# A change to a kernel

A Trainium2 kernel in raw Bass. Each change is traced through the code before it is run; then its result is given, and at the end why.

## The inputs

From the reference program:

~~~python
D_MODEL = 1024
BATCH = 1
SEQ = 1024
DEPTH = 1
N_HEADS = 8
HEAD_DIM = 64
ATT_WIDTH = N_HEADS * HEAD_DIM
PATTERNS = ((128, 1), (512, 4), (2048, 16))
SSM_GROUPS = 16
SSM_GROUP_CH = 16
SSM_WIDTH = SSM_GROUPS * SSM_GROUP_CH
SSM_STATE = 64
D_FF = 2048
CONV_W = 3
IN_WIDTH = 3 * ATT_WIDTH + SSM_WIDTH + 2 * D_MODEL
EPS = 1e-6
NEG_INF = -1e30
CHUNK = 128
A_GROUPS = 8
A_WIDTH = 512
A_HEAD = A_WIDTH // A_GROUPS
B_WIDTH = 512
CONV_WIDTH = 3
C_WIDTH = 512
POOL_WINDOWS = (2, 4, 8, 16)
C_GROUP = C_WIDTH // len(POOL_WINDOWS)
IN_TOTAL = 3 * A_WIDTH + 4 * B_WIDTH + 2 * C_WIDTH + 3 * D_MODEL
RMS_EPS = 1e-6
LN_EPS = 1e-5
_first_inputs = second_inputs
_narrow_inputs = second_inputs
_drawn_inputs = setup_inputs
def setup_inputs(seed=0):
    out = dict(first_inputs(seed))
    for name, value in second_inputs(seed + 1).items():
        if name != "x":
            out[name + "_2"] = value
    return out
def setup_inputs(seed=0):
    import zlib
    import numpy as np
    out = dict(_drawn_inputs(seed))
    spreads = {}
    factors = {'g_mix': 8.0,
     'b_gate': 8.0,
     'a_re': 64.0,
     'a_im': 46.8,
     'log_dt': 55.544,
     'b_re': 64.0,
     'b_im': 57.88,
     'c_re': 64.0,
     'c_im': 58.752,
     'b_glu': 8.0,
     'g_ffn': 5.034,
     'b_conv': 7.328}
    for name, (base, spread) in spreads.items():
        noise = np.random.default_rng([zlib.crc32(name.encode()), seed]).standard_normal(out[name].shape)
        drawn = base * np.exp(spread * noise) if base else spread * noise
        out[name] = __import__('jax').numpy.asarray(drawn.astype(out[name].dtype))
    for name, factor in factors.items():
        out[name] = (out[name] * factor).astype(out[name].dtype)
    return out
~~~

## The kernel

This version passes the check below. Parts that the changes do not touch are left out, as marked.

~~~python
from contextlib import ExitStack, contextmanager
import numpy as np
import concourse.bass as bass
from concourse import mybir
ACT = mybir.ActivationFunctionType
ALU = mybir.AluOpType
F32 = mybir.dt.float32
F32R = mybir.dt.float32r
P = 128
T = 1024
D = 1024
KD = D // P
HALF = 512
NB = 256
HEADS, HD = 8, 64
# ... lines 16 to 21 left out
CHUNK = 8
NCH = T // CHUNK
LOGC = 3
FF = 2048
# ... lines 26 to 34 left out
N_US, N_QKV, N_GATE, N_PROJ, N_OUT, N_FFN = 0, 1, 7, 15, 19, 23
N_V2, N_S, N_P, N_WO, N_END = 55, 57, 85, 97, 101
# ... lines 37 to 43 stand in the diff
UNITS = ([(kind, 0, p) for p in range(1, 8) for kind in ("fa", "fv")]
         + [("gate", g, j) for g in range(2) for j in range(4)]
# ... lines 46 to 50 left out
UNIT_OF = {u: n for n, u in enumerate(UNITS)}
# ... lines 52 to 60 left out
PREP_STEPS = 24
# ... lines 62 to 65 left out
def blocks_before(n):
    return min(max(n - N_F, 0), NF) + min(max(n - N_S, 0), NS - NF)
def units_before(n):
# ... lines 69 to 75 stand in the diff
    return sum(KIND[i] == "gate" for i in range(n % 2, n + 1, 2))
ROWS_A = dict(b_ada=48, g_mix=8, b_gate=16, g_ffn=8, b_conv=16, c=8, a_re=8, a_im=8, d_skip=2, b_glu=2,
# ... lines 78 to 85 left out
AHEAD = 3
# ... lines 87 to 92 left out
RAISED = """gate_read qkv_read o_ready proj_read out_read down_read y_ready pv f_ready pt0 sm_ready""".split()
class Steps:
    def __init__(self, eng, sem):
        self.eng, self.sem, self.base, self.n = eng, sem, 0, 0
    def __call__(self, ins):
        ins.then_inc(self.sem, 1)
# ... lines 99 to 123 left out
def build(nc, a, out):
    ctx = ExitStack()
    with ctx:
# ... lines 127 to 131 left out
        act_h = at("act_h", [P, KD, T], 0, F32R)
        act_l = at("act_l", [P, KD, T], 32 * kib, F32R)
# ... lines 134 to 251 left out
        tsum_f = [at("tb12_f", [P, KD // 2, 4, HALF], 96 * kib), at("tb34_f", [P, KD // 2, 4, HALF], two)]
        quads = at("quads", [P, 2, KD, T], 0)
# ... lines 254 to 263 left out
        NT = len(tiles)
        NH = QB
        STAGED = 5
# ... lines 267 to 318 left out
        f_in = (s["u_in"], 16 * CHUNK), (s["s5_load"], 16 * (CHUNK + 2))
# ... lines 320 to 326 left out
        def beyond(sem, count):
            return sem[0], sem[1] + count
        rden_out, rden_in, rden_ready, o_norm = (s["const_in"], 16), (s["h_out"], 16), (s["colt_read"], 1), (s["c_ready"], 6)
        h_top_out, y_back = (s["y_in"], 0), (s["y_in"], 16)
        block_low, block_high, block_sum = (s["staged"], PREP_STEPS + STAGED * HEADS), (s["p_ready"], NT), (s["pt1"], NT // 2)
        block_prod, block_copy, block_step = (s["s_ready"], NT), (s["ptshort"], NT // 2), (s["ptc0"], NT // 2)
        f_first = (s["y_spill"], 64 + 16)
# ... lines 334 to 342 left out
        def weights(name, col, n=NB, row=0, k=KD):
            w = a[name][0]
            return w[row:row + k * P, :].rearrange("(k p) n -> p k n", p=P)[:, :, col]
# ... lines 346 to 353 left out
        def bank_of(n, name):
            i = 4 * (n % 2) + "abed".index(name)
# ... lines 356 to 367 left out
        def block_bank(j, name):
            i = 4 * (j % 2) + "abed".index(name)
# ... lines 370 to 385 stand in the diff
            return h_streams[b][:]
        def first_of(c):
            return tsum_f[0][:, c // 2, 2 * (c % 2), :]
        def second_of(c):
            return tsum_f[0][:, c // 2, 2 * (c % 2) + 1, :]
# ... lines 391 to 428 left out
        def _(sp):
# ... lines 430 to 434 left out
            def ada_part_in(i):
                q, lo, hi = ADA_PARTS[i]
                for m, w in enumerate((ada_shift, ada_scale)):
                    col = slice(m * D + q * NB, m * D + q * NB + NB)
                    sp.dma_start(w[q][:, lo:hi, :], weights("w_ada", col, row=lo * P, k=hi - lo)).then_inc(ada0_in[i], 16)
            def first(k, col):
                sp.dma_start(raw[:, k, :, :], weights("w_in", bass.ds(col, NB))).then_inc(w_in_[k], 16)
            def first_chunks(lo, hi, done):
                sp.dma_start(raw[:, 0, lo:hi, :],
                             weights("w_in", bass.ds(3 * ATT, NB), row=lo * P, k=hi - lo)).then_inc(done, 16)
# ... lines 445 to 453 left out
            for m, name in enumerate(("b_re", "b_im")):
                sp.dma_start(b_in[:, m], a[name][0].rearrange("(t g) n c -> (g n) t c", g=2)).then_inc(s["s5_in"], 16)
            for m, name in enumerate(("c_re", "c_im")):
# ... lines 457 to 460 left out
            sp.dma_start(h_d[0:KD - 2].rearrange("c p t -> p c t"), h_t[:, 0:KD - 2, :]).then_inc(s["h_out"], 16)
# ... lines 462 to 469 stand in the diff
                    sp.wait_ge(s["w_split"], splits_before(n))
# ... lines 471 to 473 left out
                sp.dma_start(raw_of(n)[:, 0:kc, :],
                             weights(name, bass.ds(col, NB), row=row, k=kc)).then_inc(w_in_[k], 16)
# ... lines 476 to 520 left out
            def head(h):
                e, row = h % 2, slice(HD * (h % 2), HD * (h % 2) + HD)
                for half in range(2):
                    dst = slice(HD * half, HD * half + HD)
                    sp.dma_start(q2[dst, e, :].bitcast(F32), qk_d[h // 2, row, :]).then_inc(head_in[e], 16)
# ... lines 526 to 642 left out
            def f_store(p):
                for hl, done in enumerate((s["fh_ready"], s["f_ready"])):
                    sp.wait_ge(done, (AHEAD if hl else 0) + 2 * p + 2)
                    sp.dma_start(f_d[hl, 2 * p:2 * p + 2].rearrange("c p t -> p c t"), r3[:, 2 * hl:2 * hl + 2, :])\
                      .then_inc(f_out[0], 16)
            def f_back(q, hl, dst, tok=slice(0, T)):
                sp.dma_start(dst.bitcast(F32), f_d[hl, 4 * q:4 * q + 4, :, tok].rearrange("c p t -> p c t"))\
                  .then_inc(f_in[q % 2][0], 16)
            for j in range(4):
                load_up(j)
            for n in range(NF):
# ... lines 654 to 657 left out
                if n == NF - 1:
                    sp.wait_ge(*beyond(f_out, 32 * (KD - 1)))
                    for th in range(2):
                        sp.wait_ge(s["prod_done"], NPRE * n + 1 + th)
# ... lines 662 to 666 left out
            sp.wait_ge(s["prod_done"], NPRE * (NF - 1) + 5)
# ... lines 668 to 675 left out
            sp.wait_ge(s["prod_done"], NPRE * NF)
            for b, done in enumerate((f_first[0], f_in[1][0])):
                for hl in range(2):
                    sp.dma_start((act_h, act_l)[hl][:, 4 * b + 1:4 * b + 4:2, :].bitcast(F32),
                                 f_d[hl, 4 + 2 * b:6 + 2 * b].rearrange("c p t -> p c t")).then_inc(done, 16)
# ... lines 681 to 684 left out
            base_d = units_before(N_D)
            sp.wait_ge(s["gemm"], base_d + KD)
            sp.wait_ge(s["x_used"], NF // 2)
            def f_third(c, tok):
                for hl in range(2):
                    sp.dma_start((act_h, act_l)[hl][:, 2 * c:2 * c + 3:2, tok].bitcast(F32),
                                 f_d[hl, 8 + c:10 + c, :, tok].rearrange("c p t -> p c t")).then_inc(f_in[0][0], 16)
# ... lines 692 to 695 left out
            sp.wait_ge(s["gemm"], base_d + 2 * KD)
            f_third(2, slice(HALF, T))
            load_down(11)
            for hl in range(2):
                f_back(3, hl, (in2_h, in2_l)[hl][:])
            for j in range(12, 16):
                load_down(j)
            sp.dma_start(ln_g[:], a["ln_g_2"].partition_broadcast(P).rearrange("p a n -> p (a n)")).then_inc(s["late_in"], 16)
            sp.dma_start(ln_b[:], a["ln_b_2"].partition_broadcast(P).rearrange("p a n -> p (a n)")).then_inc(s["late_in"], 16)
            for h in range(2):
                for c in range(K2):
                    sp.dma_start(bs_row[64 * h:64 * h + 64, c, :],
# ... lines 708 to 725 left out
            def gate_out2(n):
# ... lines 727 to 729 left out
                for cg in range(2):
                    sp.dma_start(gates2_d[c + cg].rearrange("p (h t) -> p h t", h=2),
                                 quads[:, n % 2, 4 * cg:4 * cg + 4:2, HALF:T]).then_inc(g2_out[n % 2], 16)
# ... lines 733 to 735 left out
            def operand_out(x, c, n, rows, done, high, low):
                for hl, count in enumerate((high, low)):
                    sp.wait_ge(s["op_low" if hl else "op_high"], count)
                    sp.dma_start(op_d[x, hl, c:c + n].rearrange("c p t -> p c t"), r3[:, rows[hl]:rows[hl] + n, :]).then_inc(done, 16)
# ... lines 740 to 828 left out
        def _(pool):
# ... lines 830 to 931 left out
            def unit_weights(i):
# ... lines 933 to 937 left out
                if i:
                    pool.wait_ge(s["w7_done"], NPRE * i)
                    pool.wait_ge(s["sum_done"], 4 * i)
                if i == NF:
                    pool.wait_ge(s["gemm"], units_before(N_V2) + 3)
# ... lines 943 to 947 left out
                for o, x in enumerate((sum2[:], w11, sum1[:], w22, w21, w12, w12)):
                    if o == 6:
                        pool.wait_ge(s["w7_done"], NPRE * i + 6)
                        nc.gpsimd.tensor_tensor(w12, w12, sum2[:], ALU.subtract).then_inc(s["sum_done"], 1)
                        pool.wait_ge(s["sum_done"], 4 * i + 4)
                    pool.wait_ge(s["w7_high"], NPRE * i + o + 1)
                    nc.gpsimd.tensor_tensor(w7_l[:, SLOTS[o]], x, w7_h[:, SLOTS[o]].bitcast(F32), ALU.subtract)\
                      .then_inc(s["w7_done"], 1)
            def single_behind(n, m, i, kc):
                pool.wait_ge(s["prod_done"], NPRE * (i - 1) + (5 if m else 2))
                split(n, n % 2, 16 * (n // 2 + 1), None, kc)
# ... lines 959 to 974 stand in the diff
                late_half_first(n)
            for i in range(NF, NS):
# ... lines 977 to 1000 left out
        def _(pe):
# ... lines 1002 to 1355 left out
                        .then_inc(s["gemm"] if th else s["first_half"], 1)
            def seventh(n, o, bank, high, low, first, ready=None):
# ... lines 1358 to 1364 stand in the diff
                                                skip_group_check=True)
                last.then_inc(s["prod_done"], 1)
            def quarter_tokens(x, odd, th):
                return lambda c: x[:, 2 * c + odd, HALF * th:HALF * th + HALF]
            def sums(i, hl):
                return lambda c: tsum[i // 2][:, c, 2 * (i % 2) + hl, :]
# ... lines 1371 to 1376 left out
            def unit(n, early=0):
                fresh = n in (0, NF)
                if n < 2:
                    pe.wait_ge(*((s["v_read"] if n else s["a_read"]), 1))
                elif NF <= n < NF + 2:
# ... lines 1382 to 1384 left out
                seventh(n, 0, "b", sums(1, 0), sums(1, 1), True, 3 if fresh else None)
                if n < 2:
                    pe.wait_ge(*((s["v_read"] if n else s["a_read"]), 1))
                elif NF <= n < NF + 2:
# ... lines 1389 to 1400 left out
                if n in SG_AT:
                    pe.wait_ge(s["sg_read"], SG_AT.index(n) + 1)
                if n in POOL_AT:
                    pe.wait_ge(s["cp_ready"], 2 * POOL_AT.index(n) + 2)
# ... lines 1405 to 1444 left out
            def down_half(dst, q, cg, k, th, rest=None, after={}):
                tok = slice(HALF * th, HALF * th + HALF)
                for c in range(K2):
                    if rest is not None and c == K2 // 2:
                        split_done(rest)
                    high, low = down_operand(q, c, tok)
                    for p, (w, x) in enumerate(((w_h, high), (w_h, low), (w_l, high))):
                        last = nc.tensor.matmul(dst[:, tok], w[:, k, c, P * cg:P * cg + P], x,
                                                start=(c == 0 and p == 0), stop=(c == K2 - 1 and p == 2))
                    if c in after:
# ... lines 1455 to 1465 stand in the diff
                                                skip_group_check=True)
                if o < NPRE - 1:
# ... lines 1468 to 1484 stand in the diff
                block_product(j, 1, "a", block_plain(act_h, 0, 0), block_plain(act_l, 0, 0), True)
                bank_free(6, 8)
                block_product(j, 2, "e", block_sums(0, 0), block_sums(0, 1), True, 2 if fresh else None)
                bank_free(6, 4)
                block_product(j, 3, "d", block_sums(3, 0), block_sums(3, 1), True, 4 if fresh else None)
                pe.wait_ge(*beyond(block_step, 9 * j + 1))
                block_product(j, 4, "b", block_sums(2, 0), block_sums(2, 1), False, 1 if fresh else None)
                pe.wait_ge(*beyond(block_copy, 2 * j + 1))
                block_product(j, 5, "a", block_plain(act_h, 1, 0), block_plain(act_l, 1, 0), False)
                pe.wait_ge(*beyond(block_copy, 2 * j + 2))
                block_product(j, 6, "e", block_plain(act_h, 1, 1), block_plain(act_l, 1, 1), False)
            def plain_quarter(q, units):
                for u in units:
                    n = N_D + 4 * q + u // 2
                    if u % 2 == 0:
                        split_done(n)
                    if u == 0:
                        pe.wait_ge(*beyond(f_in[q % 2], 64))
                    if q == 0 and u < 4:
                        pe.wait_ge(s["c_done"], 3 * (NF - 1 + u // 2))
                        c11_out(NF - 2 + u // 2)
                    else:
                        pe.wait_ge(s["down_read"], AHEAD + 8 * q + u - 3)
                    for th in range(2):
                        last = down_half(slot(u % 4), q, u % 2, n % 2, th)
                    last.then_inc(s["gemm"], 1)
            plain_quarter(0, range(KD))
            for j in range(DB):
                block_unit(j)
            for th in range(2):
                pe.wait_ge(*beyond(f_in[0], 64 + 64 + 32 * th))
                for u in range(2):
                    if th == 0:
                        if u == 0:
                            split_done(N_D + 8)
                        pe.wait_ge(*beyond(block_step, 9 * 2 + 7 + u))
                    last = down_half(slot(u), 2, u, N_D % 2, th)
                    if th:
                        last.then_inc(s["gemm"], 1)
            for u in range(2, 4):
                if u == 2:
                    split_done(N_D + 9)
                pe.wait_ge(*beyond(block_step, 9 * 3 + 7 + u % 2))
# ... lines 1528 to 1534 stand in the diff
            for th in range(2):
                for u in range(4, KD):
                    n = N_D + 12 + u // 2
                    after = {}
                    if th == 0:
                        if u == 4:
                            pe.wait_ge(s["down_read"], AHEAD + 8 * 3 + 1)
# ... lines 1542 to 1545 left out
                    elif u == 4:
                        after[2] = lambda: statistics(acc, SQ_DOWN + 8, slot(0)[:, 0:4], 0)
                    elif u == 5:
# ... lines 1549 to 1554 left out
            def rows_tile(h, b, t, c):
                tok = slice((4 * h + t) * P, (4 * h + t + 1) * P)
                for p, (w, x) in enumerate(((w_h, act_h), (w_h, act_l), (w_l, act_h))):
# ... lines 1558 to 1603 left out
            def branch_product(m, cg):
                dst = slot(2 * (m % 2) + cg)
                for th in range(2):
                    for c in range(K2):
                        high, low = operand(m // 4, c, th)
# ... lines 1609 to 1674 left out
        def _(act):
# ... lines 1676 to 1848 left out
            for c in range(KD):
                act.wait_ge(s["mix_ready"], c + 1)
                A.activation(act_h[:, c, :], mix[:, 0, :], ACT.Copy).then_inc(s["mh_ready"], 1)
# ... lines 1852 to 1880 left out
            def weights_high(i, o):
# ... lines 1882 to 1889 left out
                if i == 0:
                    act.wait_ge(s["gemm"], units_before(N_FFN) + (2 if o < 3 else 4))
                elif i == NF:
                    act.wait_ge(s["gemm"], units_before(N_V2) + (3 if o < 3 else 4))
                else:
                    act.wait_ge(s["prod_done"], NPRE * (i - 1) + o + 1)
                A.activation(w7_h[:, SLOTS[o]], src, ACT.Copy).then_inc(s["w7_high"], 1)
            def part(n, i, func, sem, dst=None):
                if i == 0:
                    act.wait_ge(s["prod_done"], NPRE * n + 6)
# ... lines 1900 to 1902 left out
                    return
                act.wait_ge(s["c_done"], 3 * n + {3: 1, 2: 2, 1: 3}[i])
# ... lines 1905 to 1911 stand in the diff
                if o == 0:
                    act.wait_ge(s["prod_done"], NPRE * n + 2)
                    if n not in (0, 1, NF, NF + 1):
                        act.wait_ge(*released(n - 2))
                    A.activation(quad(n, 0), bank_of(n, "a"), ACT.Copy).then_inc(s["p_copied"], 1)
                else:
                    act.wait_ge(s["prod_done"], NPRE * n + 3)
                    A.activation(quad(n, 3), bank_of(n, "e"), ACT.Copy).then_inc(s["p_copied"], 1)
# ... lines 1920 to 1931 left out
            def f_high(p, cg):
# ... lines 1933 to 1936 left out
                A.activation(r3[:, cg, :].bitcast(F32R), r3[:, 2 + cg, :], ACT.Copy).then_inc(s["fh_ready"], 1)
            for b in range(KD // 2):
                sums_high(0, b)
                if b < 2:
                    act.wait_ge(s["gemm"], units_before(N_FFN) + b + 1)
                    A.activation(r3[:, b, :], slot(b), ACT.Copy).then_inc(s["a_read"], 1)
# ... lines 1943 to 1949 left out
            for n in range(NF):
# ... lines 1951 to 1988 left out
                if kind == "fa":
                    act.wait_ge(*row_free(n))
                    part(n, 0, ACT.Copy, None, r3[:, 0, 0:HALF])
# ... lines 1992 to 1996 left out
                    f_high(p, 1)
                if more:
# ... lines 1999 to 2015 stand in the diff
                    A.activation(block_place(w_h, n, o), x, ACT.Copy).then_inc(block_high[0], 1)
            def block_copies(j):
                if j < 2:
                    act.wait_ge(*beyond(f_out, 32 * KD))
                for i, (bank, place, step) in enumerate((("a", 0, 2), ("e", 3, 5))):
                    act.wait_ge(*beyond(block_prod, (NPRE - 1) * j + 2 + i))
                    if j >= 2:
# ... lines 2023 to 2034 stand in the diff
                A.activation(slot(c % 4)[:, tok] if c else acc[:], h_t[:, c, tok], ACT.Square).then_inc(s["sq_ready"], 1)
            def h_out2(half):
                act.wait_ge(s["down_read"], AHEAD + 24 + (12 if half else 4))
# ... lines 2038 to 2059 left out
            def value_rows(h, t):
                act.wait_ge(s["gemm"], units_before(N_V2) + 2 * h + 2)
# ... lines 2062 to 2075 left out
            def operands_high(x, c, dst, src):
# ... lines 2077 to 2080 left out
                A.activation(r3[:, dst, :].bitcast(F32R), r3[:, src, :], ACT.Copy).then_inc(s["op_high"], 1)
# ... lines 2082 to 2143 left out
        def _(dve):
# ... lines 2145 to 2178 left out
            def norm(before, tok, buf, g, shift, rstd, after={}, first=None, head=None, early=None):
# ... lines 2180 to 2190 left out
                for c in range(KD):
                    dve.wait_ge(s["hi_ready"], before + c + 1)
                    low, src, high = (part(c, x) for x in (act_l[:, c, tok], buf(c), act_h[:, c, tok].bitcast(F32)))
                    if shift is None:
                        ins = v.tensor_tensor(low, src, high, ALU.subtract)
                    else:
                        ins = v.scalar_tensor_tensor(low, src, shift(c), high, ALU.add, ALU.subtract)
# ... lines 2198 to 2227 left out
            def low(c, tok=slice(0, T)):
# ... lines 2229 to 2325 left out
            for x, (p, q, op) in ((xre, (cs, sn, ALU.subtract)), (xim, (sn, cs, ALU.add))):
                step(v.tensor_tensor(wa, p, wd, ALU.mult))
                step(v.tensor_tensor(we, q, wb, ALU.mult))
                ins = v.tensor_tensor(by_state(x)[:, :, 1:NCH], by_state(wa)[:, :, 0:NCH - 1], by_state(we)[:, :, 0:NCH - 1], op)
# ... lines 2330 to 2384 left out
            def ada_chunks(k, chunks):
                part = ada_parts[k % 2][:]
                for c in chunks:
# ... lines 2388 to 2395 left out
                    ins = v.scalar_tensor_tensor(part, w, c_act[:, c:c + 1], part, ALU.mult, ALU.add)
# ... lines 2397 to 2459 left out
            def residual(c, th=None):
# ... lines 2461 to 2464 left out
                else:
                    dve.wait_ge(s["gemm"], units_before(N_OUT) + c + 1)
# ... lines 2467 to 2498 left out
            base_f = units_before(N_FFN)
            sum_step = Steps(dve, s["t_sum"])
            def token_sums(phase, b):
                first, x11, x12, x21, x22 = tsum_f[1], *(tsum_f[0][:, b, i, :] for i in range(4))
                t3, t4 = first[:, b, 1, :], first[:, b, 3, :]
                if phase:
# ... lines 2505 to 2507 left out
                sum_step(v.tensor_tensor(t3, x22, x12, ALU.subtract))
                sum_step(v.tensor_tensor(x12, x12, x11, ALU.subtract))
# ... lines 2510 to 2516 stand in the diff
                if n not in (0, 1, NF, NF + 1):
                    dve.wait_ge(*released(n - 2))
                dve.wait_ge(s["prod_done"], NPRE * n + 2)
# ... lines 2520 to 2526 left out
            def middle(n):
                dve.wait_ge(s["prod_done"], NPRE * n + 5)
# ... lines 2529 to 2536 left out
            def last_sum(n):
                dve.wait_ge(s["prod_done"], NPRE * n + 7)
# ... lines 2539 to 2544 left out
            def times_first(n, row):
                dve.wait_ge(s["prod_done"], NPRE * n + 6)
                x = r3[:, row, 0:HALF]
                v.tensor_tensor(x, x, bank_of(n, "a"), ALU.mult).then_inc(s["c11_dve"], 1)
            def multiplied(n, row, i, last=False):
                dve.wait_ge(s["c_done"], 3 * n + {3: 1, 2: 2, 1: 3}[i])
                if last:
                    times(n, row, i).then_inc(s["x_used"], 1)
                else:
                    step(times(n, row, i))
            def conv_rest(p, cg):
                dve.wait_ge(s["acc_ready"], 2 * p + 2 - cg)
                a, row = r3[:, cg, :], r3[:, 2 + cg, :]
                for j in range(1, CONV):
                    ins = v.scalar_tensor_tensor(row[:, j:T], a[:, 0:T - j], col_b("w_conv", j * (FF // P) + 2 * p + cg), row[:, j:T],
# ... lines 2560 to 2562 left out
                    else:
                        ins.then_inc(s["a_read"], 1)
# ... lines 2565 to 2570 left out
            for n in range(NF):
# ... lines 2572 to 2586 left out
                elif kind == "fa":
# ... lines 2588 to 2605 left out
                if kind == "fv":
                    multiplied(n, 2, 1, last=True)
# ... lines 2608 to 2621 stand in the diff
                        ins.then_inc(s["t_sum"], 1)
                        sum_step.n += 1
                sum_step(v.tensor_tensor(t3, x22, x12, ALU.subtract))
# ... lines 2625 to 2636 stand in the diff
                v.tensor_tensor(less1, w11, w21, ALU.subtract).then_inc(block_sum[0], 1)
                dve.wait_ge(*beyond(block_sum, 4 * j + 1))
                v.tensor_tensor(sum2, sum1, w11, ALU.subtract).then_inc(block_sum[0], 1)
                dve.wait_ge(*beyond(block_sum, 4 * j + 3))
                v.tensor_tensor(less2, w12, sum2, ALU.subtract).then_inc(block_sum[0], 1)
            def block_out(j):
                def done(ins):
# ... lines 2644 to 2656 stand in the diff
                dve.wait_ge(*beyond(block_copy, 2 * j + 2))
                dve.wait_ge(*beyond(block_step, 9 * j + 2))
                done(v.tensor_tensor(block_quad(j, 3), block_quad(j, 2), block_quad(j, 3), ALU.add))
                done(v.tensor_tensor(block_quad(j, 2), block_quad(j, 2), block_bank(j, "d"), ALU.subtract))
                dve.wait_ge(*beyond(block_step, 9 * j + 3))
                onto(3, block_quad(j, 3))
                dve.wait_ge(*beyond(block_step, 9 * j + 4))
# ... lines 2664 to 2679 stand in the diff
                    if u == 0:
                        dve.wait_ge(s["down_read"], AHEAD + 8 * q)
                    v.scalar_tensor_tensor(h_t[:, u, :], slot(u % 4), mod[:, 5 * KD + u:5 * KD + u + 1], h_t[:, u, :],
                                           ALU.mult, ALU.add).then_inc(s["down_read"], 1)
                    if last and u == 1:
                        dve.wait_ge(s["sq_ready"], 13)
                        v.tensor_scalar(acc[:], acc[:], final_sq[:, 0:1], None, ALU.mult).then_inc(s["sq_used"], 1)
                    if last and u >= 1:
                        add_squares(u)
                    if u in behind:
                        behind[u]()
# ... lines 2691 to 2703 left out
            def residual2(u, th):
# ... lines 2705 to 2707 left out
                else:
                    dve.wait_ge(s["gemm"], base_d + 8 * 3 + u + 1)
                v.scalar_tensor_tensor(h_t[:, u, tok], slot(u % 4)[:, tok], mod[:, 5 * KD + u:5 * KD + u + 1], h_t[:, u, tok],
                                       ALU.mult, ALU.add).then_inc(s["down_read"], 1)
            def root_on_diagonal(count, row, cols, d):
                dve.wait_ge(s["std_ready"], count)
                step(v.reciprocal(stat[:, row, cols], stat[:, row - 1, cols]))
                on_diagonal(d, stat[:, row, cols])
            quarter(0, False, behind_first)
# ... lines 2717 to 2723 stand in the diff
            step(v.tensor_scalar(final_sq[:], final_sq[:], RMS_EPS, None, ALU.add))
            quarter(3, True)
# ... lines 2726 to 2741 left out
            dve.wait_ge(s["gemm"], units_before(N_V2))
# ... lines 2743 to 2753 left out
            def normalised_rows(tiles):
# ... lines 2755 to 2758 left out
                for t in tiles:
# ... lines 2760 to 2762 left out
                    ins = v.tensor_tensor(vg[:, t, :], vg[:, t, :], ln_b[:], ALU.add)
                    if t < QB - 1:
                        step(ins)
                    else:
                        ins.then_inc(s["vn_ready"], 1)
# ... lines 2768 to 2808 left out
            def gated_rows(n, row):
                kinds = ("z", "zb", "zc")
                dve.wait_ge(s["c11_act"], n + 1 - units_of(TIMES_FIRST, n))
                for i, (q, count) in enumerate(((0, 0), (3, 1), (2, 2), (1, 3))):
                    if count:
                        dve.wait_ge(s["z_act"], 3 * (units_of(kinds, n) - 1) + count)
                    ins = times(n, row, q)
# ... lines 2816 to 2831 left out
            for n in range(NF, NS):
# ... lines 2833 to 2888 left out
                if kind in ("cg", "bg"):
                    row = 0 if kind == "cg" else 2
# ... lines 2891 to 2946 left out
            for t in range(QB):
                most, rest = slice(0, LAST_C * P), slice(LAST_C * P, D)
                row = o_row[:, t % 2, :]
# ... lines 2950 to 2977 left out
~~~

## The check

Each version is built for the chip and then run in the instruction-level simulator with its race detector on. The run must end, and the outputs must be finite and agree with the reference within bounds. A version can fail by a data race, a semaphore race, a deadlock, NaN or inf, wrong values, a read of memory that it has not written, or a refusal by the build. The simulator fills memory that was never written with NaN and refuses most reads of bytes that still belong to an earlier tile. The race detector takes semaphore waits and drains, with what follows from them, as order. Queue order serves between TensorE's matmuls and transposes, except in the row-tile case below; on another engine it does not order a compute instruction's write after an earlier compute instruction's read, whatever the distance. It also counts as data races, when nothing orders them, two engines on one PSUM bank and 32-partition quadrant, reads included; two matmuls from different row tiles of one tiling mode into one bank and quadrant; and two Pool instructions in which different Q7 cores both read or both write the same 16 partitions, the cores being counted from each operand's start partition. A wait on an engine's compute instruction covers its earlier compute instructions. Most reads of SBUF or PSUM bytes last written under another tensor's name are refused, padding included.

## Change 1, to the kernel above

~~~diff
--- before.py
+++ after.py
@@ -37,7 +37,8 @@
 N_F = N_FFN + 2
 NF = 14
 N_D = N_F + NF
-N_DB, DB = N_D + 4, 4
+DB = 4
+BLOCKS = (*range(N_D + 4, N_D + 8), N_D + 10, N_D + 11)
 NS, NPRE = NF + N_P - N_S, 7
 SLOTS = (4, 5, 6, 0, 1, 2, 3)
 T_ORDER = (2, 0, 1, 3)
@@ -69,7 +70,7 @@
     n -= blocks_before(n)
     return 2 * n if n <= N_PROJ else 30 + 4 * (n - N_PROJ) if n <= N_OUT else 2 * n + 8
 def splits_before(n):
-    return n - blocks_before(n) - min(max(n - N_DB, 0), DB)
+    return n - blocks_before(n) - sum(b < n for b in BLOCKS)
 def units_of(kinds, n):
     return sum(k in kinds for k in KIND[:n + 1])
 def same_side(n):
@@ -370,16 +371,29 @@
             return ps[:, i // 2, HALF * (i % 2):HALF * (i % 2) + HALF]
         def block_quad(j, i):
             return block_quads[j % 2][:, i, :]
-        def block_part(b, k):
-            return 4 * b + 2 * k + 1
-        def block_tokens(hl, i, b):
-            if i < 2:
+        def block_part(group, b, k):
+            return 4 * b + 2 * k + 1 - group
+        def block_home(group, i, b):
+            if group:
+                return 4 * b + (1 if i < 2 else 3), slice(HALF * (i % 2), HALF * (i % 2) + HALF)
+            return 4 * b + 1 if i == 2 else 4 + 2 * b, slice(HALF, T)
+        def block_tokens(hl, group, i, b):
+            if group == 0 and i < 2:
                 return tsum[0][:, 2 * b + i, hl, :]
-            return (act_h, act_l)[hl][:, 4 * b + 1 if i == 2 else 4 + 2 * b, HALF:T]
-        def block_full(i, b):
-            if i < 2:
+            row, tok = block_home(group, i, b)
+            return (act_h, act_l)[hl][:, row, tok]
+        def block_full(group, i, b):
+            if group == 0 and i < 2:
                 return tsum_f[0][:, 2 * b + i, 1, :]
-            return quads[:, 1, 4 * b + 1 if i == 2 else 4 + 2 * b, HALF:T]
+            row, tok = block_home(group, i, b)
+            return quads[:, 1, row, tok]
+        def block_halves(group, b, k):
+            if group == 0:
+                return tsum_f[0][:, 2 * b + k, 0:2, :]
+            row, tok = block_home(group, k, b)
+            return quads[:, 0:2, row, tok]
+        def block_channel(j):
+            return 2 * j if j < DB else 4 + 2 * (j - DB)
         def quad(n, i):
             return quads[:, n % 2, 2 * i, HALF:T]
         def h_stream(b):
@@ -462,8 +476,8 @@
             for sem in [s[n] for n in RAISED] + gate_out:
                 sp.sem_inc(sem, AHEAD)
             def load(n, k, name, col, row=0, kc=KD):
-                if N_DB <= n - 2 < N_DB + DB:
-                    sp.wait_ge(*beyond(block_low, NPRE * (n - 2 - N_DB + 1)))
+                if n - 2 in BLOCKS:
+                    sp.wait_ge(*beyond(block_low, NPRE * (BLOCKS.index(n - 2) + 1)))
                 elif N_F <= n - 2 < N_D or N_S <= n - 2 < N_P:
                     sp.wait_ge(s["w7_done"], NPRE * blocks_before(n - 1))
                 elif N_GATE + 1 < n < N_PROJ + 2:
@@ -959,16 +973,23 @@
             for i in range(NF):
                 unit_weights(i)
             def block_lows(j):
-                n = N_DB + j
+                n = BLOCKS[j]
                 for o, x in enumerate(block_sources(n)):
                     pool.wait_ge(*beyond(block_high, NPRE * j + o + 1))
                     nc.gpsimd.tensor_tensor(block_place(w_l, n, o), x, block_place(w_h, n, o).bitcast(F32), ALU.subtract)\
                       .then_inc(block_low[0], 1)
+            def first_tokens_low():
+                for j, i in enumerate(T_ORDER):
+                    pool.wait_ge(s["t_high"], 24 + j + 1)
+                    nc.gpsimd.tensor_tensor(block_tokens(1, 1, i, 0), block_full(1, i, 0), block_tokens(0, 1, i, 0).bitcast(F32),
+                                            ALU.subtract).then_inc(s["t_low"], 1)
             for j in range(16):
                 if j < 2:
                     single_behind(N_D + j, j, NF, K2)
-                elif N_DB <= N_D + j < N_DB + DB:
-                    block_lows(N_D + j - N_DB)
+                elif N_D + j in BLOCKS:
+                    if N_D + j == BLOCKS[DB]:
+                        first_tokens_low()
+                    block_lows(BLOCKS.index(N_D + j))
                 else:
                     single(N_D + j, K2)
             for n in (N_V2, N_V2 + 1):
@@ -1358,7 +1379,7 @@
                 pe.wait_ge(s["w7_done"], NPRE * n + o + 1)
                 for c in range(KD // 2):
                     if ready is not None:
-                        pe.wait_ge(s["t_low"], (24 if n >= NF else 0) + 4 * c + ready)
+                        pe.wait_ge(s["t_low"], (32 if n >= NF else 0) + 4 * c + ready)
                     for p, (w, x) in enumerate(((w7_h, high), (w7_h, low), (w7_l, high))):
                         last = nc.tensor.matmul(bank_of(n, bank), w[:, SLOTS[o], c, :], x(c),
                                                 start=(first and c == 0 and p == 0), stop=(c == KD // 2 - 1 and p == 2),
@@ -1455,11 +1476,11 @@
                         after[c]()
                 return last
             def block_product(j, o, bank, high, low, first, ready=None):
-                n = N_DB + j
+                n = BLOCKS[j]
                 pe.wait_ge(*beyond(block_low, NPRE * j + o + 1))
                 for b in range(2):
                     if ready is not None:
-                        pe.wait_ge(s["t_low"], 16 + 4 * b + ready)
+                        pe.wait_ge(s["t_low"], 16 + 8 * (j // DB) + 4 * b + ready)
                     for p, (w, x) in enumerate(((w_h, high), (w_h, low), (w_l, high))):
                         last = nc.tensor.matmul(block_bank(j, bank), w[:, n % 2, o, P * b:P * b + P], x(b),
                                                 start=(first and b == 0 and p == 0), stop=(b == 1 and p == 2),
@@ -1468,17 +1489,19 @@
                     last.then_inc(block_prod[0], 1)
                 else:
                     last.then_inc(s["gemm"], 2)
-            def block_plain(x, k, th):
-                return lambda b: x[:, block_part(b, k), HALF * th:HALF * th + HALF]
-            def block_sums(i, hl):
-                return lambda b: block_tokens(hl, i, b)
             def block_unit(j):
+                def block_plain(x, k, th):
+                    return lambda b: x[:, block_part(j // DB, b, k), HALF * th:HALF * th + HALF]
+                def block_sums(i, hl):
+                    return lambda b: block_tokens(hl, j // DB, i, b)
                 def bank_free(drained, step):
                     if j < 2:
                         pe.wait_ge(s["down_read"], AHEAD + 2 * j + drained)
+                    elif j >= DB:
+                        pe.wait_ge(s["down_read"], AHEAD + 2 * KD + 2 * (j - DB) + drained - 4)
                     else:
                         pe.wait_ge(*beyond(block_step, 9 * (j - 2) + step))
-                fresh = j == 0
+                fresh = j % DB == 0
                 bank_free(5, 2)
                 block_product(j, 0, "b", block_sums(1, 0), block_sums(1, 1), True, 3 if fresh else None)
                 bank_free(5, 7)
@@ -1528,7 +1551,8 @@
                 for th in range(2):
                     last = down_half(slot(u), 2, u % 2, (N_D + 1) % 2, th)
                 last.then_inc(s["gemm"], 1)
-            plain_quarter(2, range(4, KD))
+            for j in range(DB, len(BLOCKS)):
+                block_unit(j)
             plain_quarter(3, range(4))
             def spread(count, dst, d):
                 everywhere(count, dst, d).then_inc(s["rstd_ready"], 1)
@@ -1905,7 +1929,7 @@
                 A.activation(dst if dst is not None else quad(n, i), quad(n, i), func).then_inc(sem, 1)
             def sums_high(phase, b):
                 for j, i in enumerate(T_ORDER):
-                    act.wait_ge(s["t_sum"], 28 * phase + 4 * b + (1, 2, 4, 4)[j])
+                    act.wait_ge(s["t_sum"], 40 * phase + 4 * b + (1, 2, 4, 4)[j])
                     A.activation(tsum[i // 2][:, b, 2 * (i % 2), :], tsum_f[i // 2][:, b, 2 * (i % 2) + 1, :], ACT.Copy)\
                      .then_inc(s["t_high"], 1)
             def copies(n, o):
@@ -1999,17 +2023,17 @@
                     weights_high(n + 1, 6)
             for cg in range(2):
                 f_high(KD - 1, cg)
-            def block_sums_high(b):
+            def block_sums_high(group, b):
                 for j, i in enumerate(T_ORDER):
-                    act.wait_ge(s["t_sum"], 16 + 6 * b + (3, 4, 6, 6)[j])
-                    A.activation(block_tokens(0, i, b), block_full(i, b), ACT.Copy).then_inc(s["t_high"], 1)
+                    act.wait_ge(s["t_sum"], 16 + 12 * group + 6 * b + (3, 4, 6, 6)[j])
+                    A.activation(block_tokens(0, group, i, b), block_full(group, i, b), ACT.Copy).then_inc(s["t_high"], 1)
             def block_weights_high(j):
-                n = N_DB + j
+                n = BLOCKS[j]
                 act.wait_ge(w_in_[n % 2], 16 * (n // 2 + 1))
                 for o, x in enumerate(block_sources(n)):
                     if (3, 0, 1, 0, 2, 0, 4)[o]:
                         act.wait_ge(*beyond(block_sum, 4 * j + (3, 0, 1, 0, 2, 0, 4)[o]))
-                    if j < 2 or o == NPRE - 1:
+                    if j < 2 or j >= DB or o == NPRE - 1:
                         act.wait_ge(s["gemm"], units_before(n - 1))
                     else:
                         act.wait_ge(*beyond(block_prod, (NPRE - 1) * (j - 2) + o + 1))
@@ -2023,12 +2047,18 @@
                         act.wait_ge(*beyond(block_step, 9 * (j - 2) + step))
                     A.activation(block_quad(j, place), block_bank(j, bank), ACT.Copy).then_inc(block_copy[0], 1)
             for b in range(2):
-                block_sums_high(b)
+                block_sums_high(0, b)
             block_weights_high(0)
             for j in range(DB):
                 block_copies(j)
                 if j + 1 < DB:
                     block_weights_high(j + 1)
+            block_sums_high(1, 0)
+            block_weights_high(DB)
+            block_sums_high(1, 1)
+            block_copies(DB)
+            block_weights_high(DB + 1)
+            block_copies(DB + 1)
             def square2(c, th=None):
                 tok = slice(0, T) if th is None else slice(HALF * th, HALF * th + HALF)
                 act.wait_ge(s["down_read"], AHEAD + 24 + c + 1 + (4 if th else 0))
@@ -2510,7 +2540,7 @@
                 sum_step(v.tensor_tensor(x22, x22, x12, ALU.subtract))
                 sum_step(v.tensor_tensor(t4, x22, x21, ALU.subtract))
                 for j, i in enumerate(T_ORDER):
-                    dve.wait_ge(s["t_high"], 24 * phase + 4 * b + j + 1)
+                    dve.wait_ge(s["t_high"], 32 * phase + 4 * b + j + 1)
                     v.tensor_tensor(tsum[i // 2][:, b, 2 * (i % 2) + 1, :], tsum_f[i // 2][:, b, 2 * (i % 2) + 1, :],
                                     tsum[i // 2][:, b, 2 * (i % 2), :].bitcast(F32), ALU.subtract).then_inc(s["t_low"], 1)
             def from_first(n):
@@ -2608,14 +2638,18 @@
             for cg in range(2):
                 f_low(KD - 1, cg)
             base_d = units_before(N_D)
-            def block_token_sums(b):
-                dve.wait_ge(*beyond(f_in[1] if b else f_first, 32))
-                x11, x12, x21, x22 = (tsum_f[0][:, 2 * b + k, th, :] for k in range(2) for th in range(2))
-                t3, t4 = (block_full(i, b) for i in (2, 3))
+            def block_token_sums(group, b):
+                if group:
+                    dve.wait_ge(s["gemm"], base_d + 2 * KD)
+                    dve.wait_ge(*beyond(f_in[0], 64 + 64 + 32 * b))
+                else:
+                    dve.wait_ge(*beyond(f_in[1] if b else f_first, 32))
+                x11, x12, x21, x22 = (block_halves(group, b, k)[:, th, :] for k in range(2) for th in range(2))
+                t3, t4 = (block_full(group, i, b) for i in (2, 3))
                 for k in range(2):
-                    row = block_part(b, k)
-                    ins = v.tensor_tensor(tsum_f[0][:, 2 * b + k, 0:2, :].rearrange("p h t -> p (h t)"),
-                                          act_h[:, row, :].bitcast(F32), act_l[:, row, :].bitcast(F32), ALU.add)
+                    high, low = (x[:, block_part(group, b, k), :].rearrange("p (h t) -> p h t", h=2).bitcast(F32)
+                                 for x in (act_h, act_l))
+                    ins = v.tensor_tensor(block_halves(group, b, k), high, low, ALU.add)
                     if k:
                         sum_step(ins)
                     else:
@@ -2625,12 +2659,15 @@
                 sum_step(v.tensor_tensor(x12, x12, x11, ALU.subtract))
                 sum_step(v.tensor_tensor(x22, x22, x12, ALU.subtract))
                 sum_step(v.tensor_tensor(t4, x22, x21, ALU.subtract))
-            def block_tokens_low(b):
+            def block_tokens_low(group, b):
+                if group:
+                    dve.wait_ge(s["t_low"], 24 + 4 * b)
                 for j, i in enumerate(T_ORDER):
-                    dve.wait_ge(s["t_high"], 16 + 4 * b + j + 1)
-                    v.tensor_tensor(block_tokens(1, i, b), block_full(i, b), block_tokens(0, i, b).bitcast(F32), ALU.subtract).then_inc(s["t_low"], 1)
+                    dve.wait_ge(s["t_high"], 16 + 8 * group + 4 * b + j + 1)
+                    v.tensor_tensor(block_tokens(1, group, i, b), block_full(group, i, b), block_tokens(0, group, i, b).bitcast(F32),
+                                    ALU.subtract).then_inc(s["t_low"], 1)
             def block_weight_sums(j):
-                n = N_DB + j
+                n = BLOCKS[j]
                 w11, w12, w21, w22, sum1, less1, sum2, less2 = block_weights(n)
                 dve.wait_ge(w_in_[n % 2], 16 * (n // 2 + 1))
                 v.tensor_tensor(sum1, w21, w22, ALU.add).then_inc(block_sum[0], 1)
@@ -2644,13 +2681,13 @@
                     ins.then_inc(block_step[0], 1)
                 def onto(i, src):
                     cg, tok = quarter_of(i)
-                    c = 2 * j + cg
+                    c = block_channel(j) + cg
                     done(v.scalar_tensor_tensor(h_t[:, c, tok], src, mod[:, 5 * KD + c:5 * KD + c + 1], h_t[:, c, tok],
                                                 ALU.mult, ALU.add))
                 dve.wait_ge(*beyond(block_prod, (NPRE - 1) * j + 2))
                 dve.wait_ge(*beyond(block_copy, 2 * j + 1))
                 done(v.tensor_tensor(block_quad(j, 1), block_bank(j, "b"), block_quad(j, 0), ALU.add))
-                if j + 1 < DB:
+                if j + 1 < len(BLOCKS) and j + 1 != DB:
                     block_weight_sums(j + 1)
                 dve.wait_ge(*beyond(block_prod, (NPRE - 1) * j + 5))
                 done(v.tensor_tensor(block_quad(j, 2), block_bank(j, "b"), block_quad(j, 0), ALU.add))
@@ -2664,16 +2701,16 @@
                 onto(2, block_quad(j, 2))
                 dve.wait_ge(*beyond(block_prod, (NPRE - 1) * j + 6))
                 onto(0, block_bank(j, "a"))
-                dve.wait_ge(s["gemm"], base_d + KD + 2 * j + 2)
+                dve.wait_ge(s["gemm"], units_before(BLOCKS[j]) + 2)
                 done(v.tensor_tensor(block_quad(j, 1), block_bank(j, "e"), block_quad(j, 1), ALU.add))
                 dve.wait_ge(*beyond(block_step, 9 * j + 8))
                 onto(1, block_quad(j, 1))
                 dve.wait_ge(*beyond(block_step, 9 * j + 9))
                 dve.sem_inc(s["down_read"], 2)
-            behind_first = {0: lambda: block_token_sums(0), 1: lambda: block_tokens_low(0), 2: lambda: block_token_sums(1),
-                            3: lambda: block_tokens_low(1), 4: lambda: block_weight_sums(0)}
+            behind_first = {0: lambda: block_token_sums(0, 0), 1: lambda: block_tokens_low(0, 0), 2: lambda: block_token_sums(0, 1),
+                            3: lambda: block_tokens_low(0, 1), 4: lambda: block_weight_sums(0)}
             def quarter(q, last, behind={}):
-                for u in range(4 if last else KD):
+                for u in range(4 if q >= 2 else KD):
                     dve.wait_ge(s["gemm"], base_d + 8 * q + u + 1)
                     if q == 0 and u in (0, 2, 4):
                         dve.wait_ge(*beyond(h2_back[u // 2], 16))
@@ -2717,7 +2754,12 @@
             dve.wait_ge(s["down_read"], AHEAD + KD)
             for j in range(DB):
                 block_out(j)
-            quarter(2, False)
+            block_token_sums(1, 0)
+            block_weight_sums(DB)
+            quarter(2, False, {1: lambda: (block_token_sums(1, 1), block_tokens_low(1, 1))})
+            dve.wait_ge(s["down_read"], AHEAD + 2 * KD + 4)
+            for j in range(DB, len(BLOCKS)):
+                block_out(j)
             dve.wait_ge(*beyond(f_out, 32 * KD))
             step(v.tensor_tensor(gain2[:], col_b("g_final", 0, KD), col_b("norm_g_2", 0, KD), ALU.mult))
             step(v.tensor_tensor(final_sq[:], col_b("g_final", 0, KD), col_b("g_final", 0, KD), ALU.mult))
~~~

### Trace

1. The hunks in order.
- Constants: `N_DB` goes; `BLOCKS` = N_D+4..7, N_D+10, N_D+11; `splits_before` subtracts the members below n.
- Token helpers get a `group`; group 1 lives in odd rows of `act_h`/`act_l`/`quads`. New `block_halves`, `block_channel`.
- SP `load`: waits `block_low` if n-2 is in `BLOCKS`.
- Pool: `block_lows` by index; new `first_tokens_low` before block 4.
- PE: `t_low` base 24→32 in `seventh`; `block_product`, `block_unit` take j up to 5; `bank_free` gets a `j >= DB` arm; units 4..7 of quarter 2 become two blocks.
- ACT: `sums_high` base 28→40; highs of group 1; blocks 4 and 5 run after block 3.
- DVE: `t_high` base 24→32; token sums and lows with group; `onto` uses `block_channel`; quarter 2 stops at u=3, then `block_out(4)` and `block_out(5)`.

2. Counters of the token sums. `t_sum`: 16 from phase 0, then 6 per `block_token_sums`; four calls give 40, matching `40 * phase`. `t_high`: 16+8+8 = 32. `t_low`: 16+8, then 4 from Pool and 4 from DVE, 32. All three new bases agree.

3. Do group 1's bytes collide? `quads` [P,2,8,1024] lies at 0, over `act_h` (0) and `act_l` (32 KiB), so `quads[:,0,r]` is `act_h` row r and `quads[:,1,r]` is `act_l` row r. For b=0: x11 and x21 are the two halves of act_h row 1, x12 and x22 those of act_l row 1; t3 and t4 are the halves of act_l row 3. Sources are rows 4b+2k = 0, 2; for b=1 rows 4, 6 into 5, 7. Sources and homes are disjoint.

4. Does a high overwrite a live x11 or x21? `block_tokens(0,1,0,0)` is x11's bytes; ACT waits `t_sum` 28+4, and step 4 is `x12 - x11`, the last use of x11. i=1 overwrites x21 at 28+6, after step 6 `x22 - x21`. i=2 waits 3 (t3 done) and goes to act_h row 3. Safe. The low is `full - high` in place in act_l: the read is of `quads` bytes last written as `quads`, the write is as `act_l`, and PE reads `act_l`. Names match.

5. Were the odd rows still in use? They held group 0. `dve.wait_ge(s["gemm"], base_d + 2 * KD)` comes first: quarter 0 gives 8 and four blocks 2 each, so 16 means group 0's matmuls are finished. ACT's later writes follow through `t_sum`, Pool's through `t_high`. Quarter 2's plain matmuls read what `f_third` loads, `2 * c:2 * c + 3:2`, the even rows.

6. Is the data there? `f_third(0, …)` gives chunks 8, 9 in rows 0, 2; `f_third(2, …)` chunks 10, 11 in rows 4, 6. PE's waits at 128 and 160 leave room for three pairs beyond 64, so c=0 must come whole and c=2 in halves; the lines of the first two pairs are left out. DVE waits 128 for b=0 and 160 for b=1. Can the third pair's increments meet the 128 wait early? The Trainium skill's DMA page warns of two transfers sharing a semaphore. PE's own th=0 wait has the same value, at the same point after gemm 16, with the third pair gated by the same count; DVE adds no weaker wait than that. Whether an unseen SP line orders the pairs is not shown, but such a line would serve both.

7. Lows. Pool increments `t_low` 25..28 after `t_high` 25..28. DVE's b=1 lows wait 28 first, so the two producers are ordered. Pool's first follows DVE's earlier ones through `t_sum` and `t_high`. PE needs 24+4b+ready with ready 3, 2, 4, 1 for i = 1, 0, 3, 2; `T_ORDER` (2,0,1,3) gives those positions. Pool touches only SBUF.

8. PSUM banks. Block 4 uses banks 0..3, slots 0 and 1; block 5 slots 2 and 3. `bank_free` for j=4: AHEAD+16+5-4 = +17 for b and a, +18 for e and d, i.e. quarter 2's u=0 and u=1 drained. j=5: +19 and +20. Then quarter 3 waits +21 for slot 0: `down_read` goes 20→22 when block 4 is out, so +21 means 22. u=1 waits 22; u=2 waits 23, met at 24, block 5 out. Correct.

9. Weights. `block_weights_high(4)` waits `units_before(N_D+9)` = base+18, the units of N_D+8, whose parity it reuses. j=5 waits base+20. `block_sum` 16.. comes from `block_weight_sums(4)` before quarter 2, and j=5 from inside `block_out(4)`; the guard `j + 1 != DB` skips it in `block_out(3)`. SP's load of N_D+12 waits `block_low` 35, of N_D+13 42. `splits_before` loses one at each block, as `block_lows` raises no `w_split`. `block_copies(4)` and `(5)` wait `9 * (j - 2) + step`, freeing `block_quads` from blocks 2 and 3.

10. Is there a cycle? DVE after u=1 waits `t_high` 29..32. ACT reaches these after `block_weights_high(4)`, needing gemm base+18 (PE's first two units) and sums already issued. Those units need split N_D+8 and `block_step` 25, 26. Pool does splits 8 and 9, then waits ACT's first group highs, which precede the weights. PE units 2, 3 need split N_D+9, also done. SP's `load_down(11)` needs Pool's split 9. Then block 4 waits `block_low`, `t_low` and `down_read`, all supplied. `block_weights_high(5)` needs DVE inside `block_out(4)`, which needs the copies issued before it. No cycle.

11. Results. Block 4 writes channels 4, 5 and block 5 channels 6, 7, the channels dropped from quarter 2. `units_before(BLOCKS[j]) + 2` is base+22 and +24, against 20 after u=3 plus 2 each. DVE waits +20 before `block_out(4)`, so h_t has its earlier writers finished. Two `sem_inc` of 2 bring `down_read` to +24, what quarter 3 waits for.

12. Could the later use of `block_quads` meet `f_back(3, …)` into `in2`? The addresses are left out. Block 3's last DVE reads of `block_quads[1]` follow gemm base+16, and no printed wait orders `f_back(3)` after them, so sharing would already race in the version that passes. The homes of the weight sums and of `ln_g` are left out, and SP's loads of `in2` and `ln_g` can now fall beside blocks 4 and 5. This remains open; no printed line makes it a fault.

13. Weighing. Counts, banks, homes and names close. The riskiest new access is the ACT high over x11 and x21 in `act_h`, closed by `(3, 4, 6, 6)[j]` on `t_sum`. Left are overlays in unseen allocations and slightly more rounding from two more seven-product blocks, a scheme whose four earlier blocks pass. The forecast is a pass.

Verdict before the run: it passes the check (chance of passing: 80 in 100).

### Result

The version failed with a data race.

~~~text
RaceCondition: Single-core race (core 0)
WRITE(act_l_50) without proper synchronization with prior op READ(quads_170) which is DVE instruction #875, but this WRITE is only synchronized with DVE instructions through #874.
Prior Instruction I-18626 : DVE TensorTensor wait:S[t_sum]>=32 out=[dt.float32@quads_170_set+9728:[[16384, 128], [1, 512]]] in=[dt.float32@quads_170_set+9728:[[16384, 128], [1, 512]], dt.float32@quads_170_set+9216:[[16384, 128], [1, 512]]] op=AluOpType.subtract  update:S[t_sum]++1
Current Instruction I-1924 :  PL TensorTensor wait:S[t_high]>=26 out=[dt.float32r@act_l_50_set+1024:[[8192, 128], [1, 512]]] in=[dt.float32@quads_170_set+9216:[[16384, 128], [1, 512]], dt.float32@act_h_49_set+1024:[[8192, 128], [1, 512]]] op=AluOpType.subtract  update:S[t_low]++1
~~~

## Trying a fix

Pool's `WRITE(act_l_50)` at offset 1024 is the low of i=0, b=0 in `first_tokens_low`. Those bytes are x12, `quads` offset 9216, which DVE #875, `x22 - x12`, reads. The steps of `block_token_sums` are two row sums, t3, `x12 - x11`, `x22 - x12`, t4, so #875 raises `t_sum` to 28+5 = 33. ACT's high for j=1 waits only 28+4 = 32, and Pool waits only that high, `t_high` 26: DVE is covered through #874. The earlier lows ran on DVE itself, behind its own step waits; giving them to Pool exposed this. Pool needs step 5 behind `t_high` 26, so entry 1 of the tuple becomes 5. Entries 0, 2 and 3 already suffice: t3's bytes have no other reader, and x22 and t4 follow step 6.

~~~diff
--- before.py
+++ after.py
@@ -2026,5 +2026,5 @@
             def block_sums_high(group, b):
                 for j, i in enumerate(T_ORDER):
-                    act.wait_ge(s["t_sum"], 16 + 12 * group + 6 * b + (3, 4, 6, 6)[j])
+                    act.wait_ge(s["t_sum"], 16 + 12 * group + 6 * b + (3, 5, 6, 6)[j])
                     A.activation(block_tokens(0, group, i, b), block_full(group, i, b), ACT.Copy).then_inc(s["t_high"], 1)
             def block_weights_high(j):
~~~

ACT's second high now follows `t_sum` 33, so Pool's write behind `t_high` 26 follows the read by #875. Step 5 of the sums waits on nothing from ACT or Pool, so no cycle appears, and no count changes. Group 0 gets the same later wait, which is harmless. The remaining risk is a second fault behind this one: the shared `f_in` count or an overlay in the left-out allocations beside blocks 4 and 5. A pass is more likely than not. Chance of passing: 70 in 100.

The patched version failed with a data race.

~~~text
RaceCondition: Single-core race (core 0)
WRITE(ln_g_75) without proper synchronization with prior op READ(block_quads1_178) which is DVE instruction #913, but this WRITE is only synchronized with DVE instructions through #908. The current op is SDMA packets on HWDGE queue of SP (qSPDynamicHW) engines 0,1,2,3,4,5,6,7,8,9,10,11,12,13,14,15 (#291 on engine 0).
Prior Instruction I-18709 : DVE TensorScalarPtr wait:S[ptc0]>=81 out=[dt.float32@h_t_89_set+7168:[[8192, 128], [1, 512]]] in=[dt.float32@block_quads1_178_set+1024:[[2048, 128], [1, 512]], dt.float32@mod_60_set+47:[[48, 128], [1, 1]], dt.float32@h_t_89_set+7168:[[8192, 128], [1, 512]]] op0=AluOpType.mult reverse0=False op1=AluOpType.add reverse1=False apply_transpose=False is_tensor_scalar_addr=False is_scalar_tensor_tensor=True is_tensor_tensor_scan=False negate_second_output=False  update:S[ptc0]++1
[cut]
~~~

### A second try, on top of the first

The first fault is gone; one that it hid now shows. SP's load of `ln_g` writes bytes of `block_quads1` that DVE #913 still reads. #913 waits `ptc0` 81, which is 32 + 9*5 + 4, and updates `h_t` at 7168, channel 7: `onto(2, block_quad(j, 2))` of block 5, its sixth step. #908 is then its first step, the one PE awaits before product 4. SP likely learns it through the split behind `load_down(15)`; nothing carries the later steps. Before the change `block_quads` ended with block 3; blocks 4 and 5 lengthened its use beside this load. SP needs all nine steps of block 5, `block_step` 9 * 6, before `ln_g`. Placed there, the wait also covers `ln_b`, `bs_row` and SP's later transfers, while quarter 3's loads stay ahead of it.

~~~diff
--- before.py
+++ after.py
@@ -715,4 +715,5 @@
             for j in range(12, 16):
                 load_down(j)
+            sp.wait_ge(*beyond(block_step, 9 * len(BLOCKS)))
             sp.dma_start(ln_g[:], a["ln_g_2"].partition_broadcast(P).rearrange("p a n -> p (a n)")).then_inc(s["late_in"], 16)
             sp.dma_start(ln_b[:], a["ln_b_2"].partition_broadcast(P).rearrange("p a n -> p (a n)")).then_inc(s["late_in"], 16)
~~~

`block_step` 54 beyond its base follows the last read of `block_quads1`, and through DVE's waits ACT's copies into it. Blocks 4 and 5 need weights only up to `load_down(11)`, already issued, so the wait closes no cycle in the printed code. It changes no count, and DVE's later steps come after it waited for 54 itself. Left are other overlays in unseen allocations and later stretches not yet reached by the run. A pass is likelier than not. Chance of passing: 75 in 100.

The patched version passed the check.

The run confirms both waits together; the first alone had cleared its race. The patched version was not run on a chip. It cures both, with some extra order: the shared tuple also delays group 0's highs, and SP's transfers behind `ln_g` wait too, whether or not they share the bytes of `block_quads`. "t3's bytes have no other reader" is false: ACT's high reads them, before `t_high` 25. How SP came to cover #908 was a guess at left-out lines.

## Why change 1 failed

The rule is in the check and the first message: a wait on an engine's compute instruction covers its earlier compute instructions, not its later ones. Before the change all lows of the block sums ran on DVE, whose own step waits had passed the last sum.

The second rule is that bytes under two names may be refilled only once the last read under the old name is ordered before the refill. Before the change `block_quads` ended with block 3. DVE finished it before quarter 2's residuals, and PE's units 4 to 7 of that quarter waited for those through `down_read`.

On a chip the first hazard is real: the Trainium skill's architecture page says engines run in parallel, ordered only by semaphores, and calls unsynchronised access to one memory a hazard. An early write would spoil x22 and then t4. How often that would happen is not run.

The trace in hindsight. Step 4 went wrong. It followed ACT's highs over x11 and x21, then passed the low with "The low is `full - high` in place in act_l", checking tensor names but not who still read those bytes. Step 7 ordered only the `t_low` increments and the data Pool reads, and step 13 named the highs alone as the riskiest access. Step 3 had already placed x12 in the first half of `act_l` row 1, the home of that low.

Step 12 named the place of the second fault, SP's load of `ln_g` beside blocks 4 and 5, and rightly left it open, since the addresses are left out. Step 13 still weighed it as a small remainder. The diff did show that `block_quads` stays in use for two more blocks while the load gains no wait on `block_step`. The patched version adds that wait.

To carry over. When an in-place operation moves to another engine, find the last reader of the bytes it overwrites and check that its wait reaches that reader. A wait that covers only its inputs being ready may stop one instruction short. When a change lengthens a buffer's use, check each later load that may share its bytes in the same way.
